# A change to a kernel

A Trainium2 kernel in raw Bass. Each change is traced through the code before it is run; then its result is given, and at the end why.

## The inputs

From the reference program:

~~~python
D_MODEL = 1024
BATCH = 1
SEQ = 512
DEPTH = 2
GRID_W = 64
CTX_LEN = 256
N_MOD = 9
D_FF = 2752
EPS = 1e-6
ATTN_HEADS = 4
Q_LORA = 256
KV_LORA = 128
NOPE_DIM = 128
ROPE_DIM = 64
AXIS_FREQS = ROPE_DIM // 4
V_DIM = 128
ATTN_WIDTH = ATTN_HEADS * V_DIM
ROPE_BASE = 10000.0
SM_SCALE = (NOPE_DIM + ROPE_DIM) ** -0.5
Q_BLOCK = 128
MLSTM_HEADS = 4
MLSTM_DH = 128
MLSTM_WIDTH = MLSTM_HEADS * MLSTM_DH
MLSTM_CHUNK = 64
CONV_K = 3
N_GATES = 4 * MLSTM_HEADS
IN_SIZES = (Q_LORA, KV_LORA, ROPE_DIM, 2 * MLSTM_WIDTH, MLSTM_WIDTH, MLSTM_WIDTH, N_GATES)
D_IN = Q_LORA + KV_LORA + ROPE_DIM + 4 * MLSTM_WIDTH + N_GATES
MIX_WIDTH = ATTN_WIDTH + MLSTM_WIDTH
kernel_name = 'hybrid_mla_mlstm_dit_block'
_drawn_inputs = setup_inputs
def setup_inputs(seed: int = 0) -> dict:
    key = jax.random.key(seed)
    ks = jax.random.split(key, 26)
    f32 = jnp.float32
    L, D = DEPTH, D_MODEL
    def nrm(k, shape, fan):
        return jax.random.normal(k, shape, f32) * (fan ** -0.5)
    def gain(k, shape):
        return 1.0 + 0.05 * jax.random.normal(k, shape, f32)
    i_bias = 0.1 * jax.random.normal(ks[20], (L, 2, MLSTM_HEADS), f32)
    f_bias = jnp.linspace(3.0, 6.0, MLSTM_HEADS, dtype=f32) + 0.1 * jax.random.normal(ks[21], (L, 2, MLSTM_HEADS), f32)
    return {
        'x': jax.random.normal(ks[0], (BATCH, SEQ, D), f32),
        'c': jax.random.normal(ks[1], (BATCH, D), f32),
        'ctx': jax.random.normal(ks[2], (BATCH, CTX_LEN, D), f32),
        'c_ctx': jax.random.normal(ks[3], (D,), f32),
        'w_mod': 0.5 * nrm(ks[4], (L, D, N_MOD * D), D),
        'b_mod': 0.02 * jax.random.normal(ks[5], (L, N_MOD * D), f32),
        'norm_pre': gain(ks[6], (L, 3, D)),
        'norm_post': gain(ks[7], (L, 3, D)),
        'ffn_w_gate': nrm(ks[8], (L, 2, D, D_FF), D),
        'ffn_w_up': nrm(ks[9], (L, 2, D, D_FF), D),
        'ffn_w_down': nrm(ks[10], (L, 2, D_FF, D), D_FF),
        'w_in': nrm(ks[11], (L, D, D_IN), D),
        'q_norm': gain(ks[12], (L, Q_LORA)),
        'w_uq': nrm(ks[13], (L, Q_LORA, ATTN_HEADS * (NOPE_DIM + ROPE_DIM)), Q_LORA),
        'kv_norm': gain(ks[14], (L, KV_LORA)),
        'w_ukv': nrm(ks[15], (L, KV_LORA, ATTN_HEADS * (NOPE_DIM + V_DIM)), KV_LORA),
        'attn_out_norm': gain(ks[16], (L, ATTN_WIDTH)),
        'conv_w': nrm(ks[17], (L, CONV_K, 2 * MLSTM_WIDTH), CONV_K),
        'conv_b': 0.02 * jax.random.normal(ks[18], (L, 2 * MLSTM_WIDTH), f32),
        'gate_b': jnp.stack([i_bias, f_bias], axis=2).reshape(L, 4, MLSTM_HEADS),
        'mlstm_norm': gain(ks[19], (L, MLSTM_WIDTH)),
        'w_out': nrm(ks[22], (L, MIX_WIDTH, D), MIX_WIDTH),
    }
def setup_inputs(seed=0):
    import zlib
    import numpy as np
    out = dict(_drawn_inputs(seed))
    spreads = {}
    factors = {'q_norm': 8.0,
     'kv_norm': 3.548,
     'attn_out_norm': 3.681,
     'conv_b': 8.0,
     'mlstm_norm': 3.385}
    for name, (base, spread) in spreads.items():
        noise = np.random.default_rng([zlib.crc32(name.encode()), seed]).standard_normal(out[name].shape)
        drawn = base * np.exp(spread * noise) if base else spread * noise
        out[name] = __import__('jax').numpy.asarray(drawn.astype(out[name].dtype))
    for name, factor in factors.items():
        out[name] = (out[name] * factor).astype(out[name].dtype)
    return out
~~~

## The kernel

This version passes the check below. Parts that the changes do not touch are left out, as marked.

~~~python
from contextlib import ExitStack
import functools
import numpy as np
import concourse.bass as bass
from concourse import mybir
F32 = mybir.dt.float32
F32R = mybir.dt.float32r
ALU = mybir.AluOpType
ACT = mybir.ActivationFunctionType
AX = mybir.AxisListType
P = 128
D = 1024
KD = D // P
SEQ = 512
CTX = 256
T = CTX + SEQ
# ... lines 17 to 19 left out
L = 2
# ... lines 21 to 27 left out
MH, MDH = 4, 128
# ... lines 29 to 43 left out
SLOTS, OWN_SLOTS = 7, 5
# ... lines 45 to 47 left out
RAW, CONV, MODR, MODR0 = 4, 2, 2, 6
HW = 384
# ... lines 50 to 52 left out
C_ID = 0
# ... lines 54 to 68 left out
def constants():
# ... lines 70 to 73 left out
    for m in range(P):
        r = m % ROPE
        base = m - r
        lo = (r // half) % 2 == 0
        src = r + half if lo else r - half
# ... lines 79 to 105 left out
def halves_of(l, sub, post):
    return full_halves(l) if (sub, post) in ((0, 0), (0, 1), (1, 0)) else out_halves(l)
# ... lines 108 to 115 left out
HEAD = 4
# ... lines 117 to 152 left out
def units_before(t): return units_before(t - 1) + tile_units(t - 1) if t > 0 else 0
@functools.cache
def splits_before(t):
    if t <= 0:
        return 0
    in_seven = strassen_tile(t - 1)
    return splits_before(t - 1) + (1 if not in_seven else 0 if (t - 1 - in_seven[0]) % 2 else QUARTERS)
# ... lines 160 to 167 left out
def tile_free(t):
    before = strassen_tile(t - 2)
    if not before:
        return units_before(t - 1)
    t0, G = before
    return units_before(t0) + 1 + max(b for b in range(QUARTERS * G) if operand_slot(G, b) // 2 == (t - t0) % 2)
def unit_of(l, i, n):
    return units_before(mix_tile0(l) + i) + n + 1
def feat_unit(l, f, n):
    if f < HEAD:
        return unit_of(l, HEAD * n + f, 0)
    if f < 12:
        return unit_of(l, QK_TILE + f - HEAD, n)
    i, f0 = (UKN_TILE, 12) if f < 16 else (UQR_TILE, 16) if f < 18 else (UQN_TILE, 18)
    return unit_of(l, i, 2 * (f - f0) + n)
VA_ORDER = [4, 5, 0, 1, 2, 3]
# ... lines 184 to 190 stand in the diff
DOWN_OUT = 2 * KD
def ffn_down0(l, j): return l * (2 * DOWN_FFN + DOWN_OUT) + j * (DOWN_FFN + DOWN_OUT)
def out_down0(l): return l * (2 * DOWN_FFN + DOWN_OUT) + DOWN_FFN
def last_down0(l, sub):
    return out_down0(l) if sub == 1 else ffn_down0(l, sub // 2) + DOWN_FFN - DOWN_OUT
def last_tile0(l, sub):
    return mix_tile0(l) + WOUT_TILE if sub == 1 else ffn_tile0(l, sub // 2) + FFN_TILES - 2 * KD
# ... lines 198 to 219 left out
def first_tile0(l, sub): return mix_tile0(l) if sub == 1 else ffn_tile0(l, sub // 2)
# ... lines 221 to 224 left out
        for sub in range(3):
# ... lines 226 to 232 left out
def pre_event(l, sub, n): return 6 * l + 2 * sub + n
def post_event(l, sub, n): return 6 * l + 2 * sub + n
PAIRS = range(0, KD, 2)
TAIL = {
    "DVE": [("mean", 1, 0), ("down", 0), ("post", 0, 0), ("down", 1), ("post", 0, 2), ("post", 0, 4), ("down", 2),
            ("post", 0, 6), ("down", 3), ("down", 4), ("mean", 0, 0), ("pre", 0, 0), ("down", 5), ("pre", 0, 2),
            ("down", 6), ("pre", 0, 4), ("down", 7), ("pre", 0, 6)],
    "ACT": [("mean", 1, 0), ("hi", 0), ("ysq", 0), ("hi", 1), ("xsq", 0, 0), ("xsq", 0, 2), ("ysq", 1), ("hi", 2),
            ("xsq", 0, 4), ("hi", 3), ("xsq", 0, 6), ("ysq", 2), ("ysq", 3), ("hi", 4), ("mean", 0, 0), ("ysq", 4),
            ("pre", 0, 0), ("hi", 5), ("ysq", 5), ("pre", 0, 2), ("hi", 6), ("ysq", 6), ("pre", 0, 4), ("ysq", 7),
            ("hi", 7), ("pre", 0, 6)],
    "POOL": [("ysq", 0), ("lo", 1), ("xsq", 0, 0), ("xsq", 0, 2), ("ysq", 1), ("xsq", 0, 4), ("xsq", 0, 6), ("ysq", 2),
             ("ysq", 3), ("lo", 4), ("ysq", 4), ("lo", 5), ("ysq", 5), ("lo", 6), ("ysq", 6), ("ysq", 7), ("lo", 7)],
    "PE": {(0, 6): ("mean", 1, 0), (1, 2): ("spread", 1, 0), (5, 3): ("mean", 0, 0), (5, 6): ("spread", 0, 0)},
}
LEAD = {
# ... lines 249 to 255 stand in the diff
FIRST = {
    "DVE": [("pre", 0, 0), ("pre", 0, 2), ("pre", 0, 4), ("root", 1), ("pre", 0, 6), ("pre", 1, 0), ("head", 0),
            ("pre", 1, 2), ("head", 1), ("pre", 1, 4), ("pre", 1, 6), ("head", 2), ("head", 3)],
    "ACT": [("split",), ("pre", 0, 0), ("pre", 0, 2), ("root", 1), ("pre", 0, 4), ("pre", 0, 6), ("pre", 1, 0),
            ("head", 0), ("pre", 1, 2), ("head", 1), ("pre", 1, 4), ("pre", 1, 6), ("head", 2), ("head", 3)],
    "POOL": [("split",)],
    "PE": {(0, 3): ("mean", 0, 1), (0, 7): ("spread", 0, 1)},
}
FIRST_STATS = [s for n in range(2) for s in [("xsq", n, k) for k in PAIRS] + [("mean", 0, n)]]
# ... lines 265 to 280 left out
def norm_orders():
    sq, mean = {}, {}
# ... lines 283 to 293 left out
        for sub in range(3):
# ... lines 295 to 303 left out
ADD_AT = {at: i for i, at in enumerate(at for at in sorted(SQ_AT, key=SQ_AT.get) if at[-1] > 0 and not paired(*at))}
def last_add(l, sub, post, n): return ADD_AT[l, sub, post, n, KD - 1 - 2 * paired(l, sub, post, n, KD - 1)]
# ... lines 306 to 332 left out
N_FEAT = 22
# ... lines 334 to 346 left out
BATCHES = [(0, 3), (3, 6), (6, 8), (8, 10)]
# ... lines 348 to 366 left out
def hybrid_backbone_kernel(nc, x, c, ctx_in, c_ctx, w_mod, b_mod, norm_pre, norm_post, ffn_w_gate, ffn_w_up,
# ... lines 368 to 370 left out
    with stack:
# ... lines 372 to 379 left out
        ps = stack.enter_context(nc.psum_tensor("ps", [P, 8, 512], F32))
# ... lines 381 to 395 left out
        kc = sb("kc", [P, 4])
# ... lines 397 to 401 left out
        sg2, af2 = [scr[:, 0], scr[:, 1]], [scr[:, 2], scr[:, 3]]
# ... lines 403 to 408 left out
        ident = cst[:, C_ID:C_ID + P]
        ones = cst[:, C_ONES:C_ONES + P]
        with ExitStack() as s:
# ... lines 412 to 422 left out
            aT = overlay("aT", [P, SLOTS, 2, T], F32R)
# ... lines 424 to 480 left out
        krg, ckv, cq = qkT[:, 7], qkT[:, 6], qkT[:, 4:6]
# ... lines 482 to 492 left out
        whi_done, wlo_done, unit_done = sem("whi_done"), sem("wlo_done"), sem("unit_done")
        silu_done, amul_done, ahi_done, alo_done, yadd_done = (
            sem(n) for n in ("silu_done", "amul_done", "ahi_done", "alo_done", "yadd_done"))
        mod_step, mod_tr, mod_sum = sem("mod_step"), sem("mod_tr"), sem("mod_sum")
        acc_done, pair_done = sem("acc_done"), sem("pair_done")
        sq_done, stat_mm, std_done, inv_done, rstd_done = (
            sem(n) for n in ("sq_done", "stat_mm", "std_done", "inv_done", "rstd_done"))
        xr_done, hhi_done, hlo_done, yr_done, x_done = (
            sem(n) for n in ("xr_done", "hhi_done", "hlo_done", "yr_done", "x_done"))
# ... lines 502 to 507 left out
        feat_out = sem("feat_out")
# ... lines 509 to 552 left out
        def _(sp):
# ... lines 554 to 699 left out
        def _(pool):
# ... lines 701 to 710 left out
            def next_lo(t, width=KD * P):
                if t + CONV < ALL_TILES and split_by_pool(t + 2):
                    cs, slot = t % 2, (t + 2) % RAW
                    pool.wait_ge(whi_done, splits_before(t + 2) + 1)
                    pool.wait_ge(wlo_done, splits_before(t + 2) + RAW)
                    pool.tensor_tensor(wsp[:, cs, 1, 0:width], raw[:, slot, 0:width],
                                       wsp[:, cs, 0, 0:width].bitcast(F32), ALU.subtract).then_inc(wlo_done, 1)
# ... lines 718 to 751 left out
            def sums_of_weights(l, j, g):
# ... lines 753 to 755 left out
                for i in range(G):
                    tg, tu = t0 + 2 * i, t0 + 2 * i + 1
                    gate, up = raw[:, tg % RAW], raw[:, tu % RAW]
# ... lines 759 to 768 left out
                    if i > 0:
                        pool.wait_ge(wlo_done, before + 6)
                    pool.tensor_tensor(wsum[:, 1], wsum[:, 0], gate[:, 0:W], ALU.subtract).then_inc(wsum_done, 1)
                    if i > 0:
                        pool.wait_ge(wlo_done, before + 7)
                    pool.tensor_tensor(up[:, 0:W], gate[:, 0:W], up[:, 0:W], ALU.subtract).then_inc(wsum_done, 1)
                    pool.wait_ge(wsum_done, s0 + 4 * i + 2)
                    if i > 0:
                        pool.wait_ge(wlo_done, before + 9)
                    pool.tensor_tensor(wsum[:, 2], gate[:, W:2 * W], wsum[:, 1], ALU.subtract).then_inc(wsum_done, 1)
            def steps(which, prev, cur):
                for kind, *at in which:
                    if kind == "split":
                        for t in range(CONV):
                            pool.wait_ge(whi_done, t + 1)
                            pool.tensor_tensor(wsp[:, t, 1], raw[:, t], wsp[:, t, 0].bitcast(F32), ALU.subtract
                                               ).then_inc(wlo_done, 1)
# ... lines 786 to 819 left out
            def carried(l, h):
                lo = 0 if l < L - 1 else CTX
# ... lines 822 to 829 left out
                for d in range(2):
                    pool.tensor_tensor(q[:, d, lo:T], q[:, d, lo:T], qkT[:, h, lo:T], ALU.mult).then_inc(qs_done, 1)
# ... lines 832 to 859 left out
            for l in range(L):
                for sub in range(3):
# ... lines 862 to 870 left out
                    if sub == 1:
                        pool.wait_ge(x_done, KD * (post_event(l, 0, 1) + 1))
# ... lines 873 to 882 left out
        def _(act):
# ... lines 884 to 888 left out
            def w_hi(t, used, width=KD * P):
# ... lines 890 to 892 left out
                if used is not None:
                    act.wait_ge(unit_done, used)
                act.activation(wsp[:, t % 2, 0, 0:width], raw[:, t % RAW, 0:width], ACT.Copy).then_inc(whi_done, 1)
            def operand_hi(t0, G, m):
# ... lines 897 to 899 left out
                gate, up = raw[:, tg % RAW], raw[:, tu % RAW]
# ... lines 901 to 905 left out
                act.wait_ge(unit_done, operand_free(t0, G, m))
                act.activation(wsp[:, (t0 + z // 2) % 2, 0, z % 2 * W:(z % 2 + 1) * W], src, ACT.Copy).then_inc(whi_done, 1)
            def square(l, sub, post, n, k):
# ... lines 909 to 913 left out
                else:
                    act.wait_ge(x_done, KD * (post_event(l, sub, n) - 2) + k + 1)
# ... lines 916 to 924 left out
                else:
                    i = ADD_AT[l, sub, post, n, k]
                    if i >= NSQ:
                        act.wait_ge(acc_done, i - NSQ + 1)
# ... lines 929 to 937 left out
            def high(l, sub, n, k):
                a, w = halves_of(l, sub, 0)[n]
                act.wait_ge(xr_done, KD * pre_event(l, sub, n) + k + 1)
# ... lines 941 to 944 left out
            def next_hi(t, width=KD * P):
                if t + CONV >= ALL_TILES:
                    return
                seven = strassen_tile(t + 2)
                if seven:
                    for m in range(2 * (t + 2 - seven[0]), 2 * (t + 2 - seven[0]) + 2):
                        operand_hi(*seven, m)
                    return
                w_hi(t + 2, tile_free(t + 2), width)
            def steps(which, prev, cur):
                for kind, *at in which:
                    if kind == "hi":
                        k = at[0]
                        next_hi(last_tile0(*prev) + KD + k, last_width(*prev) if k < KD - CONV else KD * P)
                    if kind == "head":
                        next_hi(first_tile0(*cur) + at[0])
                    if kind == "split":
                        for t in range(CONV):
                            w_hi(t, None)
                    if kind == "mean":
# ... lines 965 to 970 stand in the diff
                        a, w = halves_of(*prev, 1)[1]
                        y = yF[:, at[0], a:a + w]
                        act.wait_ge(sq_done, SQ_AT[prev + (1, 1, at[0])] + 1)
                        act.activation(y, y, ACT.Copy, scale=gcol[:, 2, at[0], 0:1]).then_inc(yg_done, 1)
                    if kind == "out":
                        i = at[0]
                        act.wait_ge(otr, i + 1)
                        act.activation(ostage[:, i // 2, (i % 2) * 512:(i % 2 + 1) * 512], ps[:, i], ACT.Copy
                                       ).then_inc(oev, 1)
                    if kind == "xsq":
                        for kk in (at[1], at[1] + 1):
                            square(*cur, 0, at[0], kk)
# ... lines 983 to 988 stand in the diff
                    next_hi(last_tile0(l, sub) + k, last_width(l, sub))
                    if late is not None:
                        late(k)
            def ffn(l, j):
                t0, q0 = ffn_tile0(l, j), ffn_pair0(l, j)
                hv = halves_of(l, 2 * j, 1)
                if (l, j) == (0, 0):
                    act.wait_ge(xev, 2 * KD)
                else:
# ... lines 998 to 1017 stand in the diff
                        act.wait_ge(unit_done, units_before(t) + n + 1)
                        act.wait_ge(amul_done, q + n + 1)
                        act.activation(sg2[n][lo:P, 0:w], ps[0:P - lo, n, 0:w], ACT.Silu).then_inc(silu_done, 1)
                    next_hi(t, down_width(t + 2))
                    for n, (a, w) in enumerate(hv):
                        act.wait_ge(amul_done, q + n + 3)
                        act.activation(aT[lo:P, k, 0, a:a + w], af2[n][lo:P, 0:w], ACT.Copy).then_inc(ahi_done, 1)
                    if not half:
                        next_hi(t + 1, down_width(t + 3))
# ... lines 1027 to 1031 left out
                def input_hi(dst, src, w, n):
                    act.wait_ge(tsum_done, 40 * (2 * l + j) + n)
                    act.activation(dst, src[:, :, 0:w], ACT.Copy).then_inc(thi_done, 1)
                def seven(t0, G, i, g):
# ... lines 1036 to 1046 left out
                    def late_gate(q, c):
                        act.wait_ge(comb_done, 7 * c + 7)
                        act.activation(sg2[1][:, 0:w], sg2[1][:, 0:w], ACT.Silu).then_inc(silu_done, 1)
                    def late_hi(q, i):
                        act.wait_ge(amul_done, q + 4)
                        act.activation(aT[:, i, 0, a1:a1 + w], af2[1][:, 0:w], ACT.Copy).then_inc(ahi_done, 1)
                    act.wait_ge(unit_done, u0 + 1)
                    if c > 0:
                        act.wait_ge(comb_done, 7 * c - 2)
                    act.activation(p1[:, 0:w], ps[:, 0, 0:w], ACT.Copy).then_inc(part_out, 1)
# ... lines 1057 to 1067 left out
                    act.activation(sg2[0][:, 0:w], sg2[0][:, 0:w], ACT.Silu).then_inc(silu_done, 1)
# ... lines 1069 to 1071 left out
                    act.wait_ge(amul_done, q + 3)
                    act.activation(aT[:, i, 0, a0:a0 + w], af2[0][:, 0:w], ACT.Copy).then_inc(ahi_done, 1)
# ... lines 1074 to 1083 left out
                for g, (c0, G) in enumerate(GROUPS):
                    t0 = up_tile0(l, j, g)
                    if g < classical_groups(l, j):
# ... lines 1087 to 1091 left out
                        if g == 0 and has_sevens(l, j):
                            act.wait_ge(x_spilled, 16 * (2 * l + j + 1))
                            act.wait_ge(xr_done, KD * (pre_event(l, 2 * j, 1) + 1))
# ... lines 1095 to 1098 left out
                    if g == last:
# ... lines 1100 to 1103 left out
                        act.wait_ge(unit_done, units_before(last_tile0(l, 2 * j)))
# ... lines 1105 to 1108 left out
                    for s in range(KD):
# ... lines 1110 to 1112 left out
                        if g == classical_groups(l, j) - 1 and s == 1:
                            act.wait_ge(unit_done, units_before(t0))
                            input_hi(hn[:, 0, 0:KD // 2, hv[1][0]:hv[1][0] + w], tS, w, 24)
            def mixer(l):
                t0 = mix_tile0(l)
                fb = 2 * N_FEAT * l
                def hi_after(i):
                    next_hi(t0 + i)
                def evac(f, dst, halves, ns=(0, 1)):
                    for n in ns:
                        a, w = halves[n]
                        act.wait_ge(unit_done, feat_unit(l, f, n))
# ... lines 1125 to 1134 stand in the diff
                    hi_after(HEAD + f)
                act.wait_ge(gb_in, 64 * (l + 1))
                for z, dst in enumerate((rI, rX)):
                    for n, (a, w) in enumerate(fh):
                        act.wait_ge(sel_done, 8 * l + 2 * z + n + 1)
                        act.activation(dst[:, a:a + w], ps[0:GROW, 6 + n, 0:w], ACT.Identity,
                                       bias=gb[0:GROW, z:z + 1]).then_inc(gates_out, 1)
                    evac(2 + z, low[2 + z], fh, (1,))
                    hi_after(HEAD + 2 + z)
                for i, (src, halves) in enumerate(((ckv, fh), (cq[:, 0], oh), (cq[:, 1], oh))):
                    for n, (a, w) in enumerate(halves):
# ... lines 1146 to 1149 left out
                        act.wait_ge(feat_out, fb + 2 * HEAD)
# ... lines 1151 to 1163 left out
                for n in range(KD):
# ... lines 1165 to 1177 left out
                    act.wait_ge(feat_out, fb + 2 * f + 2)
                    lo = halves[0][0]
# ... lines 1180 to 1196 left out
                for i, tt in enumerate(o_tts(l)):
                    act.wait_ge(unit_done, unit_of(l, UKN_TILE - 1, i))
# ... lines 1199 to 1205 left out
                for i, tt in enumerate(VA_ORDER):
                    act.wait_ge(unit_done, unit_of(l, UVA_TILE, i))
                    act.activation(va[:, tt], ps[:, tt], ACT.Copy).then_inc(va_out, 1)
# ... lines 1209 to 1238 left out
                def decay_exp(h):
                    lo = 0 if l < L - 1 else CTX
                    act.wait_ge(dg_done, heads_before(l, h) + 1)
                    act.activation(decay[:, h, :, lo:T], decay[:, h, :, lo:T], ACT.Exp).then_inc(dx_done, 1)
# ... lines 1243 to 1318 left out
            def silu_conv(l, n):
                lo = (out_halves(l) if n < MH else full_halves(l))[0][0]
                act.wait_ge(ctap_done, KD * l + n + 1)
                act.activation(qkT[:, n, lo:T], cv[n % 2][:, lo:T], ACT.Silu).then_inc(conv_done, 1)
# ... lines 1323 to 1326 left out
            act.activation(silc[:, 0], vecB[:, 0, VB_C:VB_C + KD], ACT.Silu).then_inc(silu_done, 1)
            act.activation(silc[:, 1], vecB[:, 0, VB_CC:VB_CC + KD], ACT.Silu).then_inc(silu_done, 1)
# ... lines 1329 to 1353 left out
        def _(dve):
# ... lines 1355 to 1359 left out
            def w_lo(t, width=KD * P):
                dve.wait_ge(whi_done, splits_before(t) + 1)
                dve.tensor_tensor(wsp[:, t % 2, 1, 0:width], raw[:, t % RAW, 0:width],
                                  wsp[:, t % 2, 0, 0:width].bitcast(F32), ALU.subtract).then_inc(wlo_done, 1)
            def operand_lo(t0, G, m):
                i, q = m // QUARTERS, m % QUARTERS
                z, W = operand_slot(G, m), KD // 2 * P
                gate, up = raw[:, (t0 + 2 * i) % RAW], raw[:, (t0 + 2 * i + 1) % RAW]
                src = (gate[:, 0:W], wsum[:, 1], up[:, 0:W], wsum[:, 0], gate[:, W:2 * W], up[:, W:2 * W], wsum[:, 2])[q]
                at = slice(z % 2 * W, (z % 2 + 1) * W)
                dve.wait_ge(whi_done, splits_before(t0) + m + 1)
                dve.tensor_tensor(wsp[:, (t0 + z // 2) % 2, 1, at], src, wsp[:, (t0 + z // 2) % 2, 0, at].bitcast(F32),
                                  ALU.subtract).then_inc(wlo_done, 1)
            def next_lo(t, width=KD * P):
                if t + CONV >= ALL_TILES or split_by_pool(t + 2):
                    return
                seven = strassen_tile(t + 2)
                if seven:
                    for m in range(2 * (t + 2 - seven[0]), 2 * (t + 2 - seven[0]) + 2):
                        operand_lo(*seven, m)
                    return
                if split_by_pool(t + 1):
                    dve.wait_ge(wlo_done, splits_before(t + 2) + RAW)
                w_lo(t + 2, width)
# ... lines 1384 to 1408 left out
            def columns(l, sub, i):
# ... lines 1410 to 1412 left out
                if i < 2 and (l, sub) != (0, 0):
                    dve.wait_ge(hlo_done, KD * pre_event(l, sub, 0))
                if i == 2 and (l, sub) != (0, 0):
                    dve.wait_ge(x_done, KD * post_event(l, sub, 0))
# ... lines 1417 to 1425 left out
            def inv_root(l, sub, post, n):
# ... lines 1427 to 1429 left out
                dve.reciprocal(inv[:, e % 2, 0:nt], ps[:, 6 + e % 2, HW:HW + nt]).then_inc(inv_done, 1)
# ... lines 1431 to 1433 left out
            def pre(l, sub, n, k):
# ... lines 1435 to 1437 left out
                if k == 0:
                    dve.wait_ge(rstd_done, MEAN_AT[l, sub, 0, n] + 1)
                    if (l, sub) != (0, 0):
                        prev = (l, sub - 1) if sub else (l - 1, 2)
                        dve.wait_ge(x_done, KD * (post_event(*prev, n) + 1))
                    if n == 1:
                        dve.wait_ge(hlo_done, KD * p)
                for kk in (k, k + 1):
                    if kk >= 2:
                        dve.wait_ge(hlo_done, KD * p + kk - 1)
# ... lines 1448 to 1451 left out
                    ins.then_inc(xr_done, 1)
                for kk in (k, k + 1):
                    dve.wait_ge(hhi_done, KD * p + kk + 1)
# ... lines 1455 to 1460 left out
            def post_norm(l, sub, n, k):
# ... lines 1462 to 1465 left out
                if k == 0:
# ... lines 1467 to 1471 left out
                    dve.wait_ge(hlo_done, KD * (pre_event(l, sub, 1) + 1 + (n if has_next(after(l, sub)) else 0)))
                    if r > 0:
                        dve.wait_ge(x_done, KD * r)
                for kk in (k, k + 1):
                    if kk >= 2:
                        dve.wait_ge(x_done, KD * r + kk - 1)
                    dve.tensor_tensor(tmp2[kk % 2][:, 0:w], y[:, kk, a:a + w], rstd[:, 0:w], ALU.mult
                                      ).then_inc(yr_done, 1)
                for kk in (k, k + 1):
                    dve.wait_ge(yr_done, KD * r + kk + 1)
# ... lines 1482 to 1485 left out
                    ins.then_inc(x_done, 1)
            def down_evac(unit, dt, hv, n, before):
                a, w = hv[n]
                dve.wait_ge(unit_done, unit)
# ... lines 1490 to 1496 left out
            def steps(which, prev, cur):
                for kind, *at in which:
# ... lines 1499 to 1504 left out
                    if kind == "pair":
                        w = halves_of(*cur, 0)[1][1]
                        dve.wait_ge(sq_done, SQ_AT[cur + (0, 1, KD - 1)] + 1)
# ... lines 1508 to 1517 left out
            def last_evac(l, sub, n, dt, bank):
# ... lines 1519 to 1521 left out
                dve.wait_ge(unit_done, units_before(last_tile0(l, sub)) + KD * n + dt + 1)
# ... lines 1523 to 1526 left out
                    dve.tensor_tensor(dst, src, dst, ALU.add).then_inc(yadd_done, 1)
            def last_pass(l, sub, late=None):
                t0 = last_tile0(l, sub)
                for dt in range(KD):
                    last_evac(l, sub, 0, dt, 4 + dt % 2)
                    next_lo(t0 + dt, last_width(l, sub))
                    if late is not None:
                        late(dt)
# ... lines 1535 to 1559 stand in the diff
                        mod_tiles(u, (e,))
                        if e == 7:
                            summed.append(u)
                def reduce_last():
                    while summed:
                        u = summed.pop()
                        mod_reduce(u, u // MOD_UNITS, u % MOD_UNITS)
                def width_of(t):
# ... lines 1568 to 1576 left out
                def chunk(t, q, k, g, i, half=False):
# ... lines 1578 to 1584 left out
                    up = units_before(t + 1) if not half else units_before(t)
# ... lines 1586 to 1591 left out
                def seven(t0, G, i, g):
# ... lines 1593 to 1603 left out
                    def late_product(q):
                        dve.wait_ge(silu_done, q + 4)
                        dve.tensor_tensor(af2[1][:, 0:w], af2[1][:, 0:w], sg2[1][:, 0:w], ALU.mult).then_inc(amul_done, 1)
                    def active_lo(q, i, n, a):
                        dve.wait_ge(ahi_done, q + n + 1)
# ... lines 1609 to 1617 left out
                    dve.wait_ge(unit_done, u0 + 2)
                    dve.tensor_tensor(p16[:, 0:w], ps[:, 1, 0:w], p1[:, 0:w], ALU.add).then_inc(comb_done, 1)
                    dve.wait_ge(unit_done, u0 + 3)
# ... lines 1621 to 1623 left out
                    dve.wait_ge(unit_done, u0 + 4)
                    dve.wait_ge(comb_done, 7 * c + 2)
                    dve.tensor_tensor(af2[1][:, 0:w], ps[:, 3, 0:w], p167[:, 0:w], ALU.add).then_inc(comb_done, 1)
# ... lines 1627 to 1631 left out
                    dve.wait_ge(unit_done, u0 + 5)
                    dve.tensor_tensor(sg2[0][:, 0:w], ps[:, 4, 0:w], p1[:, 0:w], ALU.add).then_inc(comb_done, 1)
                    dve.wait_ge(unit_done, u0 + 6)
                    dve.tensor_tensor(af2[0][:, 0:w], ps[:, 5, 0:w], p167[:, 0:w], ALU.add).then_inc(comb_done, 1)
                    low(m0 + 9)
                    dve.wait_ge(silu_done, q + 3)
                    dve.wait_ge(comb_done, 7 * c + 6)
                    dve.tensor_tensor(af2[0][:, 0:w], af2[0][:, 0:w], sg2[0][:, 0:w], ALU.mult).then_inc(amul_done, 1)
                    low(m0 + 10)
                    dve.wait_ge(unit_done, u0 + 7)
                    dve.tensor_tensor(sg2[1][:, 0:w], ps[:, 2, 0:w], p16[:, 0:w], ALU.add).then_inc(comb_done, 1)
# ... lines 1643 to 1675 left out
            def mixer(l):
                t0 = mix_tile0(l)
                fb = 2 * N_FEAT * l
# ... lines 1679 to 1711 left out
                for tt in range(NT):
                    dve.wait_ge(unit_done, unit_of(l, QK_TILE - 1, tt))
# ... lines 1714 to 1730 left out
                def gate_rows():
# ... lines 1732 to 1735 left out
                    first, end = m[b, :, 0:1], m[f, :, P - 1:P]
# ... lines 1737 to 1819 left out
                def states(h, b):
                    first, last = BATCHES[b]
# ... lines 1822 to 1865 left out
                def gated(h, z):
                    tts = triples(l)[z]
                    g = otok[:, tts[0]:tts[-1] + 1, h * MDH:(h + 1) * MDH]
                    dve.wait_ge(mo_out, out_no(l, h, z) + 1)
                    link(dve.tensor_tensor(g, g, hh2[:, h % 2, tts[0]:tts[-1] + 1], ALU.mult))
# ... lines 1871 to 1944 left out
            dve.memset(zeroc, 0.0).then_inc(wlo_done, RAW)
            dve.memset(kc[:, 3:4], 0.0).then_inc(amul_done, 2)
            dve.wait_ge(amul_done, 2)
            dve.memset(kc[:, 3:4], 0.0).then_inc(yadd_done, 2)
            dve.wait_ge(yadd_done, 2)
            dve.memset(kc[:, 3:4], 0.0).then_inc(alo_done, 2)
            dve.wait_ge(alo_done, 2)
            dve.memset(kc[:, 3:4], 0.0).then_inc(mod_step, MOD_FREE)
# ... lines 1953 to 1962 left out
            for i in range(2 * KD):
                dve.wait_ge(xtr, i + 1)
                n, k = i // KD, i % KD
                dve.tensor_copy(xT[:, k, n * HW:(n + 1) * HW], ps[:, 2 + i % 4, 0:HW]).then_inc(xev, 1)
# ... lines 1967 to 1993 left out
        def _(pe):
            def three(dst, w, x, first, last):
                pe.matmul(dst, w(0), x(0), start=first, stop=False)
                pe.matmul(dst, w(0), x(1), start=False, stop=False)
                return pe.matmul(dst, w(1), x(0), start=False, stop=last)
            def weight(cs, at, width=P):
                return lambda p: wsp[:, cs, p, at:at + width]
            def mean(l, sub, post, n):
# ... lines 2002 to 2005 left out
                pe.wait_ge(acc_done, last_add(l, sub, post, n) + 1)
# ... lines 2007 to 2015 left out
            def rstd_used(l, sub, post, n):
                if post:
                    pe.wait_ge(yr_done, KD * (post_event(l, sub, n) + 1))
                else:
                    pe.wait_ge(xr_done, KD * (pre_event(l, sub, n) + 1))
            def spread(l, sub, post, n):
# ... lines 2022 to 2024 left out
                for t in range(nt):
                    ins = pe.matmul(ps[:, 6 + e % 2, t * P:(t + 1) * P], inv[:, e % 2, t:t + 1].broadcast_to([P, P]),
                                    ident, start=True, stop=True)
# ... lines 2028 to 2040 left out
            def mod0_turn(u):
# ... lines 2042 to 2044 left out
                pe.transpose(ps[:, 2 + u % 2, 0:P], macc[:, u % 2, 0:P], ident).then_inc(mod_tr, 1)
# ... lines 2046 to 2052 left out
            def normal(p, k, a, w):
                return hn[:, p, k, a:a + w]
# ... lines 2055 to 2058 left out
            def output(bank, cs, G, a, w, x, ready=None, half=False):
# ... lines 2060 to 2069 left out
                ins.then_inc(unit_done, 1)
                if ready is not None:
                    ready(G)
            def last_output(l, sub, n, dt, s, ready=None):
                a, w = halves_of(l, sub, 1)[n]
                pe.wait_ge(wlo_done, splits_before(last_tile0(l, sub) + KD * n + dt) + 1 + RAW)
# ... lines 2076 to 2094 left out
            def active(q, G, n):
                def ready(k):
                    late = {0: 4, G - 2: 2, G - 1: 1} if n == 0 else {G - 1: 0}
                    if k in late:
                        pe.wait_ge(alo_done, q + 2 - late[k])
                return ready
            def head(l, sub, n, k, ready):
                t = first_tile0(l, sub) + HEAD * n + k
# ... lines 2103 to 2108 stand in the diff
                def hook(k):
                    if ready is not None and k < KD:
                        ready(k)
                    if (i, k) in hooks:
                        kind, post, n = hooks[i, k]
                        (mean if kind == "mean" else spread)(*(prev if post else cur), post, n)
                return hook
            def lead(hooks, prev, cur):
                for k in range(HEAD):
                    if k == 2 and cur != (0, 0):
# ... lines 2119 to 2130 left out
            def rows_out(i):
                tt, half = NTC + i // 2, i % 2
                pe.wait_ge(x_done, KD * (post_event(L - 1, 2, 0) + 1))
# ... lines 2134 to 2145 left out
            def token_rows(dt):
                a, w = halves_of(L - 1, 2, 1)[1]
                for i in {3: (0, 1), 4: (2, 3)}.get(dt, ()):
                    pe.wait_ge(x_done, KD * (post_event(L - 1, 1, 1) + 1))
                    pe.wait_ge(alo_done, ffn_pair0(L - 1, 1) + 2 * NCH + 2)
                    if i >= 2:
                        pe.wait_ge(xt_out, i - 1)
                    for m in range(4):
                        ins = pe.transpose(ps[:, 2 * (i % 2), m * P:(m + 1) * P],
                                           xT[:, 4 * (i % 2) + m, a + i // 2 * P:a + (i // 2 + 1) * P], ident)
                    ins.then_inc(xt_tr, 1)
            def ffn(l, j):
# ... lines 2158 to 2167 stand in the diff
                def turn_last():
                    while to_turn:
                        mod_turn(to_turn.pop())
                def chunk(t, q, first, half, g, i):
                    for wi, freed in ((0, silu_done), (1, amul_done))[:1 if half else 2]:
# ... lines 2173 to 2178 stand in the diff
                        mods(g, UP, 2 * i + wi)
                        if g > 0:
                            turn_last()
                def product(t0, G, m, bank, x):
                    z = operand_slot(G, m)
                    pe.wait_ge(wlo_done, splits_before(t0) + m + 1 + RAW)
                    K = KD // 2
                    for k in range(K):
                        ins = three(ps[:, bank, 0:hv[0][1]], weight((t0 + z // 2) % 2, (z % 2 * K + k) * P),
                                    lambda p: x(p, k), k == 0, k == K - 1)
                    ins.then_inc(unit_done, 1)
                def seven(t0, G, i, g):
# ... lines 2191 to 2194 left out
                    if i == 0:
                        pe.wait_ge(amul_done, q + 2)
# ... lines 2197 to 2214 left out
                for g, (c0, G) in enumerate(GROUPS):
# ... lines 2216 to 2227 left out
                    for s in range(KD):
                        pe.wait_ge(wlo_done, splits_before(t0 + s) + 1 + RAW)
# ... lines 2230 to 2239 left out
            def mixer(l):
                t0 = mix_tile0(l)
                fb = 2 * N_FEAT * l
                fh, oh = full_halves(l), out_halves(l)
                def split(i):
                    pe.wait_ge(wlo_done, splits_before(t0 + i) + 1 + RAW)
                    return (t0 + i) % 2
                def feature(f, cs, K, wat, x, halves, step=P):
                    for n, (a, w) in enumerate(halves):
# ... lines 2249 to 2251 left out
                        ins.then_inc(unit_done, 1)
# ... lines 2253 to 2258 left out
                def lat_stat(i, src, halves, first, last):
                    for n, (a, w) in enumerate(halves):
                        pe.wait_ge(lsq_done, 6 * l + 2 * i + n + 1)
                        pe.matmul(ps[:, 6 + n, 0:w], ones, sq2[n][:, 0:w], start=first, stop=last
                                  ).then_inc(lstat_done, 1)
                def token_major(i, j, tts, width, freed):
                    cs = split(i)
                    for tt in tts:
                        if j == 0:
                            freed(tt)
                        for k in range(2):
                            ins = three(ps[:, tt, 0:width], lambda p: hn[:, p, 2 * j + k, tt * P:(tt + 1) * P],
                                        lambda p: wsp[:, cs, p, k * MW:(k + 1) * MW], j == 0 and k == 0,
# ... lines 2272 to 2283 stand in the diff
                pe.wait_ge(feat_out, fb + 2)
                head(l, 1, 1, 3, None)
                pe.wait_ge(gates_out, 4 * l + 4)
                small(2, cst[:, C_KD:C_KD + P], krg, fh)
                def v_free(tt):
                    pe.wait_ge(feat_out, fb + 2 * HEAD)
                    if tt == 3:
                        pe.wait_ge(kro_out, 4 * l + 2)
                        small(3, cst[:, C_KSW:C_KSW + P], krg, fh)
# ... lines 2293 to 2301 left out
                for n in range(KD):
# ... lines 2303 to 2306 left out
                    else:
                        pe.wait_ge(feat_out, fb + 2 * (f - 1))
# ... lines 2309 to 2317 left out
                def o_free(tt):
                    pe.wait_ge(feat_out, fb + 24)
# ... lines 2320 to 2331 left out
                for h in range(HEADS):
                    if h < 2:
                        pe.wait_ge(o_outs, o_before(l) + len([tt for tt in o_tts(l) if tt < 2 * (h + 1)]))
                    else:
                        pe.wait_ge(feat_out, fb + 2 * (12 + h - 1))
                    feature(12 + h, cs, 1, h * P, lambda p, k, a, w: ckn[:, p, a:a + w], fh)
                cs = split(UVA_TILE)
                for tt in VA_ORDER:
                    pe.wait_ge(o_outs, o_before(l) + len(o_tts(l)))
                    pe.wait_ge(feat_out, fb + 2 * (15 if tt in (0, 1) else 16 if tt in (2, 3) else 12))
                    three(ps[:, tt], lambda p: ckn[:, p, tt * P:(tt + 1) * P], weight(cs, 0, HEADS * P), True, True
                          ).then_inc(unit_done, 1)
# ... lines 2344 to 2351 left out
                for h in range(HEADS):
                    pe.wait_ge(feat_out, fb + 2 * (18 + h - 1))
                    feature(18 + h, cs, 2, h * P, lambda p, k, a, w: cqn[:, p, k, a:a + w], oh, HEADS * NOPE)
                    if h < 2:
                        z = h
                        for n, (a, w) in enumerate(oh):
                            pe.wait_ge(feat_out, fb + 2 * (16 + z) + n + 1)
# ... lines 2359 to 2363 left out
                def scores(i):
                    h, tt = items[i]
                    if i < 2:
                        pe.wait_ge(feat_out, fb + 2 * (N_FEAT - 1 + i))
# ... lines 2368 to 2409 left out
                def source_scores(h, p):
                    part, bank = score_parts(l)[p], score_bank(l, h, p)
# ... lines 2412 to 2551 left out
                    lead(lead_steps(l, sub, "PE"), (l, sub - 1) if sub else (l - 1, 2), (l, sub))
                    late = mixer(l) if sub == 1 else ffn(l, sub // 2)
                    last_pass(l, sub, late)
                    tail(tail_steps(l, sub, "PE"), (l, sub), after(l, sub))
# ... lines 2556 to 2573 left out
~~~

## The check

Each version is built for the chip and then run in the instruction-level simulator with its race detector on. The run must end, and the outputs must be finite and agree with the reference within bounds. A version can fail by a data race, a semaphore race, a deadlock, NaN or inf, wrong values, a read of memory that it has not written, or a refusal by the build. The simulator fills memory that was never written with NaN and refuses most reads of bytes that still belong to an earlier tile.

## Change 1, to the kernel above

~~~diff
--- before.py
+++ after.py
@@ -184,7 +184,7 @@
 def feat_seq(f, n): return HEAD * n + f if f < HEAD else 2 * f + n
 def feat_bank(f, n):
     return HEAD_BANKS[n][f] if f < HEAD else 2 * (f % 2) + n
-HEAD_BANKS = [[0, 2, 4, 5], [6, 3, 0, 2]]
+HEAD_BANKS = [[0, 2, 4, 5], [6, 0, 3, 2]]
 OUT_BANKS = [0, 2, 4, 5]
 def ffn_pair0(l, j): return 2 * NCH * (2 * l + j)
 DOWN_FFN = 2 * KD * len(GROUPS)
@@ -249,7 +249,7 @@
     "DVE": [("mean", 1, 1), ("post", 1, 0), ("post", 1, 2), ("post", 1, 4), ("head", 1), ("post", 1, 6), ("pair",),
             ("head", 2), ("mean", 0, 1)] + [("pre", 1, k) for k in PAIRS],
     "ACT": [("mean", 1, 1), ("head", 0), ("xsq", 1, 0), ("xsq", 1, 2), ("head", 1), ("xsq", 1, 4), ("xsq", 1, 6),
-            ("head", 2), ("mean", 0, 1), ("head", 3)] + [("pre", 1, k) for k in PAIRS],
+            ("head", 2), ("mean", 0, 1), ("first",), ("head", 3)] + [("pre", 1, k) for k in PAIRS],
     "POOL": [("head", 0)] + [("xsq", 1, k) for k in PAIRS[:3]] + [("head", 3)],
     "PE": {(0, 5): ("mean", 1, 1), (0, 6): ("spread", 1, 1), (3, 6): ("mean", 0, 1), (3, 8): ("spread", 0, 1)},
 }
@@ -965,6 +965,8 @@
                         root(*(prev if at[0] else cur), *at)
                     if kind == "root":
                         root(*cur, 0, *at)
+                    if kind == "first":
+                        first_out(*cur)
                     if kind == "ysq":
                         square(*prev, 1, 1, at[0])
                     if kind == "gain":
@@ -983,6 +985,19 @@
                     if kind == "pre":
                         for kk in (at[1], at[1] + 1):
                             high(*cur, at[0], kk)
+            def first_out(l, sub):
+                a, w = halves_of(l, sub, 0)[0]
+                src = ps[:, HEAD_BANKS[0][0], 0:w]
+                if sub == 1:
+                    act.wait_ge(yr_done, KD * (post_event(l, 0, 1) + 1))
+                    act.wait_ge(x_done, KD * (post_event(l, 0, 1) + 1))
+                    act.wait_ge(unit_done, feat_unit(l, 0, 0))
+                    act.activation(krg[:, a:a + w], src, ACT.Copy).then_inc(feat_out, 1)
+                    return
+                act.wait_ge(unit_done, units_before(first_tile0(l, sub)) + 1)
+                act.wait_ge(acc_done, last_add(l, sub, 0, 1) + 1)
+                act.wait_ge(amul_done, ffn_pair0(l, sub // 2) + 1)
+                act.activation(sg2[0][:, 0:w], src, ACT.Silu).then_inc(silu_done, 1)
             def last_pass(l, sub, late=None):
                 for k in range(KD):
                     square(l, sub, 1, 0, k)
@@ -998,20 +1013,30 @@
                     act.wait_ge(x_done, KD * (pre_event(l, 2 * j, 1) - 1))
                 if has_sevens(l, j):
                     act.dma_start(spill[:, :, hv[0][0]:T], xT[:, :, hv[0][0]:T]).then_inc(x_spilled, 16)
-                for n, (a, w) in enumerate(hv):
-                    for b in range(2):
-                        t, q = t0 + HEAD * n + 2 * b, q0 + 2 * n + b
-                        act.wait_ge(unit_done, units_before(t) + 1)
-                        act.wait_ge(acc_done, last_add(l, 2 * j, 0, 1) + 1)
-                        act.wait_ge(amul_done, q + 1)
-                        act.activation(sg2[b][:, 0:w], ps[:, HEAD_BANKS[n][2 * b], 0:w], ACT.Silu
-                                       ).then_inc(silu_done, 1)
-                        if n == 1:
-                            next_hi(t)
-                        act.wait_ge(amul_done, q + 3)
-                        act.activation(aT[:, b, 0, a:a + w], af2[b][:, 0:w], ACT.Copy).then_inc(ahi_done, 1)
-                        if n == 1:
-                            next_hi(t + 1)
+                def gated(n, b):
+                    t, q, w = t0 + HEAD * n + 2 * b, q0 + 2 * n + b, hv[n][1]
+                    act.wait_ge(unit_done, units_before(t) + 1)
+                    act.wait_ge(acc_done, last_add(l, 2 * j, 0, 1) + 1)
+                    act.wait_ge(amul_done, q + 1)
+                    act.activation(sg2[b][:, 0:w], ps[:, HEAD_BANKS[n][2 * b], 0:w], ACT.Silu
+                                   ).then_inc(silu_done, 1)
+                def active_hi(n, b):
+                    a, w = hv[n]
+                    act.wait_ge(amul_done, q0 + 2 * n + b + 3)
+                    act.activation(aT[:, b, 0, a:a + w], af2[b][:, 0:w], ACT.Copy).then_inc(ahi_done, 1)
+                if (l, j) == (0, 0):
+                    gated(0, 0)
+                gated(0, 1)
+                active_hi(0, 0)
+                next_hi(t0 + HEAD)
+                active_hi(0, 1)
+                next_hi(t0 + HEAD + 1)
+                gated(1, 0)
+                active_hi(1, 0)
+                gated(1, 1)
+                next_hi(t0 + HEAD + 2)
+                active_hi(1, 1)
+                next_hi(t0 + HEAD + 3)
                 def chunk(t, q, k, half=False):
                     lo = OVER if half else 0
                     for n, (a, w) in enumerate(hv):
@@ -1125,10 +1150,8 @@
                         act.activation(dst[:, a:a + w], ps[:, feat_bank(f, n), 0:w], ACT.Copy).then_inc(feat_out, 1)
                 fh, oh = full_halves(l), out_halves(l)
                 low = (krg, ckv, cq[:, 0], cq[:, 1])
-                act.wait_ge(yr_done, KD * (post_event(l, 0, 1) + 1))
-                act.wait_ge(x_done, KD * (post_event(l, 0, 1) + 1))
                 act.dma_start(spill[:, :, oh[0][0]:T], xT[:, :, oh[0][0]:T]).then_inc(mx_spilled, 16)
-                for f in range(HEAD):
+                for f in range(1, HEAD):
                     evac(f, low[f], fh, (0,))
                 for f in range(2):
                     evac(f, low[f], fh, (1,))
@@ -1535,25 +1558,37 @@
             def ffn(l, j):
                 t0, q0, d0 = ffn_tile0(l, j), ffn_pair0(l, j), ffn_down0(l, j)
                 hv = halves_of(l, 2 * j, 1)
-                def activated(q, b, kc, a, w, bank, up, lo=0):
+                def product(q, b, w, bank, up, lo=0):
                     dve.wait_ge(unit_done, up)
                     dve.wait_ge(silu_done, q + 3)
                     dve.wait_ge(alo_done, q + 1)
                     dve.tensor_tensor(af2[b][lo:P, 0:w], ps[lo:P, bank, 0:w], sg2[b][lo:P, 0:w], ALU.mult
                                       ).then_inc(amul_done, 1)
+                def active_low(q, b, kc, a, w, lo=0):
                     dve.wait_ge(ahi_done, q + 1)
                     low = aT[0:HALF, kc, 0, a:a + w] if lo else aT[:, kc, 1, a:a + w]
                     dve.tensor_tensor(low, af2[b][lo:P, 0:w], aT[lo:P, kc, 0, a:a + w].bitcast(F32), ALU.subtract
                                       ).then_inc(alo_done, 1)
+                def activated(q, b, kc, a, w, bank, up, lo=0):
+                    product(q, b, w, bank, up, lo)
+                    active_low(q, b, kc, a, w, lo)
+                def head_product(n, b):
+                    product(q0 + 2 * n + b, b, hv[n][1], HEAD_BANKS[n][2 * b + 1], units_before(t0 + HEAD * n + 2 * b) + 2)
+                def head_low(n, b):
+                    active_low(q0 + 2 * n + b, b, b, *hv[n])
                 dve.wait_ge(hlo_done, KD * (pre_event(l, 2 * j, 1) + 1))
-                for n, (a, w) in enumerate(hv):
-                    for b in range(2):
-                        t = t0 + HEAD * n + 2 * b
-                        if n == 1:
-                            next_lo(t)
-                        activated(q0 + 2 * n + b, b, b, a, w, HEAD_BANKS[n][2 * b + 1], units_before(t) + 2)
-                        if n == 1:
-                            next_lo(t + 1)
+                head_product(0, 0)
+                head_product(0, 1)
+                head_low(0, 0)
+                next_lo(t0 + HEAD)
+                head_low(0, 1)
+                next_lo(t0 + HEAD + 1)
+                head_product(1, 0)
+                head_low(1, 0)
+                next_lo(t0 + HEAD + 2)
+                head_product(1, 1)
+                head_low(1, 1)
+                next_lo(t0 + HEAD + 3)
                 summed = []
                 def mods(g, phase, step):
                     for u, e in mod_pieces(l, j, g, phase, step):
@@ -2103,6 +2138,25 @@
                 a, w = halves_of(l, sub, 0)[n]
                 pe.wait_ge(wlo_done, splits_before(t) + 1 + RAW)
                 output(HEAD_BANKS[n][k], t % 2, KD, a, w, normal, ready)
+            def warm(bank, count):
+                for _ in range(count):
+                    pe.matmul(ps[:, bank, HW:HW + P], ident, ident, start=True, stop=True)
+            def head_pair(l, sub, n, ready, free):
+                t = first_tile0(l, sub) + HEAD * n
+                a, w = halves_of(l, sub, 0)[n]
+                for k in range(0, KD, 2):
+                    for i in range(2):
+                        if k == 0:
+                            pe.wait_ge(wlo_done, splits_before(t + i) + 1 + RAW)
+                            if i == 1 and free is not None:
+                                pe.wait_ge(*free)
+                        for kk in (k, k + 1):
+                            if i == 0:
+                                ready(kk)
+                            ins = three(ps[:, HEAD_BANKS[n][i], 0:w], weight((t + i) % 2, kk * P),
+                                        lambda p: normal(p, kk, a, w), kk == 0, kk == KD - 1)
+                        if k == KD - 2:
+                            ins.then_inc(unit_done, 1)
             def input_ready(l, sub, n):
                 return lambda k: k < KD and pe.wait_ge(hlo_done, KD * pre_event(l, sub, n) + k + 1)
             def small_steps(hooks, i, prev, cur, ready=None):
@@ -2158,10 +2212,12 @@
                 t0, q0, d0 = ffn_tile0(l, j), ffn_pair0(l, j), ffn_down0(l, j)
                 hv = halves_of(l, 2 * j, 1)
                 assert hv == halves_of(l, 2 * j, 0)
-                for k in range(HEAD):
-                    if k >= 2:
-                        pe.wait_ge(silu_done if k == 2 else amul_done, q0 + 3)
-                    head(l, 2 * j, 1, k, input_ready(l, 2 * j, 1) if k == 0 else None)
+                if (l, j) != (0, 0):
+                    warm(HEAD_BANKS[0][3], 8 if hv[1][1] == HW else 6)
+                head_pair(l, 2 * j, 1, input_ready(l, 2 * j, 1), (silu_done, q0 + 3))
+                head(l, 2 * j, 1, 2, None)
+                pe.wait_ge(amul_done, q0 + 3)
+                head(l, 2 * j, 1, 3, None)
                 to_turn = []
                 def mods(g, phase, step):
                     to_turn.extend(u for u, e in mod_pieces(l, j, g, phase, step) if e == 7)
@@ -2173,6 +2229,8 @@
                         pe.wait_ge(wlo_done, splits_before(t + wi) + 1 + RAW)
                         for n, (a, w) in enumerate(hv):
                             pe.wait_ge(freed, q + 1 + max(n, first))
+                            if g == 0 and (i, wi, n) == (0, 0, 0):
+                                pe.wait_ge(amul_done, q0 + 5)
                             output(2 * wi + n, (t + wi) % 2, KD, a, w, normal)
                         if g == 0:
                             turn_last()
@@ -2272,12 +2330,10 @@
                                         j == 3 and k == 1)
                         if j == 3 or tt == tts[-1]:
                             ins.then_inc(unit_done, 1)
-                head(l, 1, 1, 0, input_ready(l, 1, 1))
-                head(l, 1, 1, 1, None)
+                warm(HEAD_BANKS[0][3], 8)
+                head_pair(l, 1, 1, input_ready(l, 1, 1), (feat_out, fb + 1))
                 pe.wait_ge(feat_out, fb + feat_seq(0, 1) + 1)
-                pe.wait_ge(xr_done, KD * (pre_event(l, 1, 1) + 1))
                 small(0, cst[:, C_SELI:C_SELI + GROW], krg, fh, GROW)
-                pe.wait_ge(feat_out, fb + 1)
                 head(l, 1, 1, 2, None)
                 pe.wait_ge(gates_out, 4 * l + 2)
                 small(1, cst[:, C_SELF:C_SELF + GROW], krg, fh, GROW)
~~~

### Trace

1. Hunks in order.
- `HEAD_BANKS[1]`: [6,3,0,2] becomes [6,0,3,2].
- LEAD/ACT and `steps`: new `("first",)` before `("head", 3)`.
- New `first_out`: evacuates bank 0, half 0, to `krg` or `sg2[0]`, incrementing `feat_out` or `silu_done`.
- ACT ffn head split into `gated` and `active_hi`, reordered.
- ACT mixer: two waits and `evac(0, ..., (0,))` move into `first_out`.
- DVE ffn head split into `product` and `active_low`, reordered.
- PE: new `warm` (bank 5, columns 384:512) and `head_pair`.
- PE ffn: `warm`, `head_pair`, then heads 2 and 3.
- PE chunk: extra wait on `amul_done, q0 + 5`.
- PE mixer: `warm`, `head_pair`; the `xr_done` wait and the old place of `feat_out, fb+1` go.

2. Are the counts preserved? `feat_out` reaches fb+1 in `first_out`, then f=1..3 bring it to fb+4. Half 1 of f=0 makes it fb+5, equal to `feat_seq(0,1)+1` = 5. `silu_done` starts with two increments from `silc`, so q0+3 means the first gate. For (0,0), FIRST has no "first" and `gated(0, 0)` runs in `ffn`; for every other pair `first_out` supplies it. Counts agree.

3. Are the FFN head banks free? Half 0 uses gate/up 0/2 and 4/5; half 1 uses 6/0 and 3/2. `head_pair` waits `silu_done >= q0+3` before bank 0, whose half-0 gate is then read. Head 2 writes bank 3, which the old head 1 wrote with no extra wait. Head 3 waits `amul_done >= q0+3`, the product that read bank 2. These close.

4. The first chunk after the head has q = q0+4. Bank 0 now holds an up output read by product(1,0), amul value q0+5, which is the added wait. Bank 2 is read by product(1,1), amul q0+6; the old code had the same need, met by `q + 1 + max(n, first)` with first = 1. That value also puts `silu_done` at q0+6 before the first output, which covers bank 3. `seven` waits `amul_done, q + 2`, which is past q0+6. Closed, with the call supplying `first` left out.

5. Mixer banks: `head_pair` waits `feat_out, fb+1` before bank 0. `small(0)` needs bank 6, covered by fb+5. The removed `xr_done` wait protected the rstd bank; `input_ready` has waited `hlo_done` for all eight k, which follows the eight `xr_done`. Head 3 into bank 2 follows `feat_out, fb+2`. `v_free` waits fb+8. No hole.

6. Can the new order deadlock? PE needs tiles t0+4 and t0+5 together; LEAD converts them in "head" 2 and 3, after units t0+2 and t0+3. ACT then runs gated(0,1), active_hi(0,0) (amul q0+3), next_hi (tile t0+6, needs unit t0+4), active_hi(0,1) (amul q0+4). DVE issues both products before its first low, so both amul values arrive. PE's pair needs only the early silu. Next: gated(1,0); product(1,0) needs unit t0+5, silu q0+5 and alo q0+3; then active_hi(1,0), gated(1,1), next_hi for t0+8. DVE's `next_lo(t0+6)` waits that conversion, whose inputs are unit t0+6 and amul q0+4. No cycle.

7. Does `first_out` write early over live data? It follows `("mean", 0, 1)`, so the root, and therefore the PE mean, is past. `last_add` for half 1 covers the squares in scratch. In the mixer, `yr_done` and `x_done` for half 1 precede the `krg` write, as before. Bank 0 is read after its unit. `tmp2`'s address is left out; the old silu also had no `hlo_done` wait on ACT while the last DVE lows could be reading `tmp2`, so overlap with `sg2[0]` is not indicated.

8. Interleaved accumulation in `head_pair`: units i=0 and i=1 use banks 6 and 0. Each group starts at kk == 0 and stops at kk == 7, and the two are in different banks, so one bank's `first_mm` cannot clear the other's bits. Both increments come in order. Good.

9. `warm`: `pe.matmul(ps[:, bank, HW:HW + P], ident, ident, start=True, stop=True)`, bank 5, bytes 1536 to 2047, no wait and no increment. The operands are fp32 SBUF, the output fp32 PSUM; `spread` already takes `ident` as an operand, so they are legal. Is a reader of bank 5 pending? Head 3 of half 0 has just written bank 5, columns 0 to w. In the FFN, DVE reads it in `head_product(0, 1)`; in the mixer, ACT reads it in `evac(3, low[3], fh, (0,))`.

10. What orders those reads against `warm`? The DVE product waits `unit_done` of head 3, raised before `warm`; `silu_done` from gated(0,1), which depends on an older unit; and `hlo_done` of half 1. The last chain goes back to `spread(0,1)` at hook (3,8), again before `warm`. ACT's evac waits `feat_unit(l, 3, 0)` and follows the highs, also rooted in that spread. The first PE increment after `warm` is in `head_pair`, and neither read waits for it. So TensorE writes and a VectorE or ScalarE read share bank 5, all quadrants, unordered.

11. Does the column split close it? Data bytes are disjoint: reads stay in 0:384. The Trainium skill (PSUM page) says disjoint columns of one bank × quadrant still collide and that guarding goes by bank. In practice eight small matmuls follow the spread at once, while the readers follow the whole half-1 norm chain, so a clash in time is unlikely. A detector that works by ordering and bank reports it; one by bytes or actual overlap in time does not.

12. Weighing: bank reassignments, counts, slots and the reordered chains close. The riskiest new access is `warm` on bank 5; no semaphore line closes it, only the disjoint columns and elapsed time. The forecast leans to a reported PSUM bank conflict, with passing close behind.

Verdict before the run: it fails with a data race (chance of passing: 48 in 100).

### Result

The version failed with a data race.

~~~text
PsumBankConflict: PSUM bank conflict (core 0): Activation READ(ps) and the earlier PE WRITE(ps) both use PSUM bank 5, partitions 0-31, and nothing orders them: the earlier instruction is PE instruction #3383 and engine Activation is only synchronized with PE instructions through #3375.
Prior Instruction I-20031 :  PE Matmult out=[dt.float32@ps_set+2944:[[4096, 128], [1, 128]]] in=[dt.float32@cst_set:[[970, 128], [1, 128]], dt.float32@cst_set:[[970, 128], [1, 128]]] start_tensor_calc=True stop_tensor_calc=True tile_size=(128, 128) tile_position=(0, 0) 
Current Instruction I-4387 : ACT Activation wait:S[unit_done]>=190 out=[dt.float32@qkT_set+3840:[[6144, 128], [1, 384]]] in=[dt.float32@ps_set+2560:[[4096, 128], [1, 384]], 0, 1, 0] func=ActivationFunctionType.Copy  update:S[feat_out]++1
~~~

## Trying a fix

Steps 9 to 11 found it: the PE Matmult #3383 at ps+2944 (2560 + 384) is `warm`; the Activation read at ps+2560 into qkT+3840 is `evac` of f = 3, synchronized only through #3375. The FFN call has the same slip against `head_product(0, 1)`.

~~~diff
--- before.py
+++ after.py
@@ -2214,5 +2214,5 @@
                 assert hv == halves_of(l, 2 * j, 0)
                 if (l, j) != (0, 0):
-                    warm(HEAD_BANKS[0][3], 8 if hv[1][1] == HW else 6)
+                    warm(HEAD_BANKS[1][0], 8 if hv[1][1] == HW else 6)
                 head_pair(l, 2 * j, 1, input_ready(l, 2 * j, 1), (silu_done, q0 + 3))
                 head(l, 2 * j, 1, 2, None)
@@ -2331,5 +2331,5 @@
                         if j == 3 or tt == tts[-1]:
                             ins.then_inc(unit_done, 1)
-                warm(HEAD_BANKS[0][3], 8)
+                warm(HEAD_BANKS[1][0], 8)
                 head_pair(l, 1, 1, input_ready(l, 1, 1), (feat_out, fb + 1))
                 pe.wait_ge(feat_out, fb + feat_seq(0, 1) + 1)
~~~

Bank 6 is the first bank that `head_pair` restarts, and the half-0 heads use only banks 0, 2, 4 and 5, so no half-0 head reader is pending there. Its older norm readers likely precede `spread(0, 1)`; the half-1 rstd must be in bank 7, since the old head 0 wrote bank 6 after only the first `hlo_done`. The main risk is a later fault hidden so far: `first_out` before FFN 1, or the reordered FFN heads with sevens. Passing is more likely than not. Chance of passing: 77 in 100.

The patched version passed the check.

The run confirms that bank 6 is free for both `warm` calls in the order the detector sees; the patched version was not run on a chip. The patch cures the fault. It keeps the count and place of the matmuls, adds no wait and gives up no part of the change. A wait for `feat_out` before `warm` would also cure the mixer pair, but would hold the filler back. The FFN line was never tested alone. That older norm readers of bank 6 are done was partly a guess at left-out lines.

## Why change 1 failed

The PSUM page gives the deciding rule: two engines in one bank and quadrant collide even at disjoint columns. Before the change PE's first head write after half 0 went to bank 6, behind `input_ready`; the `spread` at hook (3, 8), which comes between them, writes bank 6 or 7. No PE write to bank 5 stood between head 3 of half 0 and the reads of its result.

By the PSUM page a run on a chip would go wrong if the accesses overlap in time: error 1004 and mostly wrong data for the reader. Not run.

The trace in hindsight. The forecast before the first run was right. Steps 9 and 10 decided it: they found bank 5, named `evac(3, low[3], fh, (0,))`, and showed that its unit precedes `warm`.

One recount in step 6: "whose inputs are unit t0+6 and amul q0+4" gives too low a value. ACT's `active_hi(1, 0)` stands before that `next_hi` and waits q0 + 2 + 3 = q0+5. `head_product(1, 0)` supplies it before DVE's `next_lo`, so this chain still closes.

Steps 4 and 7 rested partly on left-out lines, and step 11's "a clash in time is unlikely" was a guess. The result settles step 11's doubt about the detector: it needs neither shared bytes nor observed overlap. The FFN pair on bank 5 was not reported; the mixer's `warm` comes first, since `(0, 0)` skips it. The patched version moves both calls and passes, so the reordered heads and `first_out` hid no second fault that the check finds.

To carry over. When filler matmuls with no wait are added to keep the tensor engine busy, list every pending read or write by another engine in the PSUM bank and quadrants they write, whatever its columns. Unused columns of a bank that another engine has yet to evacuate are not free in the quadrants it reads.
